# A change to a kernel

A Trainium2 kernel in Tile. Each change is traced through the code before it is run; then its result is given, and at the end why.

## The inputs

From the reference program:

~~~python
D_MODEL = 1024
BATCH = 1
SEQ = 1024
DEPTH = 1
ROPE_THETA = 10000.0
RMS_EPS = 1e-6
NEG_INF = -1e30
MLA_HEADS = 8
MLA_Q_RANK = 256
MLA_KV_RANK = 128
MLA_NOPE_DIM = 64
MLA_ROPE_DIM = 32
MLA_V_DIM = 64
MLA_QK_DIM = MLA_NOPE_DIM + MLA_ROPE_DIM
MLA_WIDTH = MLA_HEADS * MLA_V_DIM
Q_BLOCK = 128
DIL_CONFIGS = ((128, 1), (512, 4), (2048, 16))
DIL_GROUPS = len(DIL_CONFIGS)
DIL_HEADS_PER_GROUP = 8
DIL_HEAD_DIM = 64
DIL_HEADS = DIL_GROUPS * DIL_HEADS_PER_GROUP
DIL_QKV_WIDTH = DIL_HEADS * DIL_HEAD_DIM
DIL_WIDTH = DIL_HEADS_PER_GROUP * DIL_HEAD_DIM
IN_SPLITS = (MLA_Q_RANK, MLA_KV_RANK, MLA_ROPE_DIM, MLA_WIDTH,
             DIL_QKV_WIDTH, DIL_QKV_WIDTH, DIL_QKV_WIDTH, DIL_WIDTH,
             D_MODEL, D_MODEL)
IN_WIDTH = sum(IN_SPLITS)
kernel_name = "hybrid_mla_dilated_gated_encoder"
_drawn_inputs = setup_inputs
def setup_inputs(seed: int = 0) -> dict:
    key = jax.random.key(seed)
    ks = jax.random.split(key, 14)
    f32 = jnp.float32
    def normal(k, shape, fan_in):
        return jax.random.normal(k, shape, f32) * fan_in ** -0.5
    def gain(k, shape):
        return 1.0 + 0.02 * jax.random.normal(k, shape, f32)
    x = jax.random.normal(ks[0], (BATCH, SEQ, D_MODEL), f32)
    positions = jnp.broadcast_to(jnp.arange(SEQ, dtype=jnp.int32)[None, :], (BATCH, SEQ))
    return {
        "x": x,
        "positions": positions,
        "attn_norm_g": gain(ks[1], (DEPTH, D_MODEL)),
        "w_in": normal(ks[2], (DEPTH, D_MODEL, IN_WIDTH), D_MODEL),
        "b_gate": 0.02 * jax.random.normal(ks[3], (DEPTH, 2 * D_MODEL), f32),
        "mla_q_norm_g": gain(ks[4], (DEPTH, MLA_Q_RANK)),
        "mla_kv_norm_g": gain(ks[5], (DEPTH, MLA_KV_RANK)),
        "w_uq": normal(ks[6], (DEPTH, MLA_Q_RANK, MLA_HEADS * MLA_QK_DIM), MLA_Q_RANK),
        "w_ukv": normal(ks[7], (DEPTH, MLA_KV_RANK, MLA_HEADS * (MLA_NOPE_DIM + MLA_V_DIM)), MLA_KV_RANK),
        "w_o_mla": normal(ks[8], (DEPTH, MLA_WIDTH, D_MODEL), MLA_WIDTH),
        "w_o_dil": normal(ks[9], (DEPTH, DIL_WIDTH, D_MODEL), DIL_WIDTH),
        "w_out": normal(ks[10], (DEPTH, D_MODEL, D_MODEL), D_MODEL),
        "final_norm_g": gain(ks[11], (D_MODEL,)),
    }
def setup_inputs(seed=0):
    import zlib
    import numpy as np
    out = dict(_drawn_inputs(seed))
    spreads = {}
    factors = {'attn_norm_g': 8.0,
     'b_gate': 21.74,
     'mla_q_norm_g': 8.0,
     'mla_kv_norm_g': 8.0,
     'final_norm_g': 8.012}
    for name, (base, spread) in spreads.items():
        noise = np.random.default_rng([zlib.crc32(name.encode()), seed]).standard_normal(out[name].shape)
        drawn = base * np.exp(spread * noise) if base else spread * noise
        out[name] = __import__('jax').numpy.asarray(drawn.astype(out[name].dtype))
    for name, factor in factors.items():
        out[name] = (out[name] * factor).astype(out[name].dtype)
    return out
~~~

## The kernel

This version passes the check below. Parts that the changes do not touch are left out, as marked.

~~~python
from contextlib import ExitStack
import numpy as np
import concourse.bacc as bacc
import concourse.bass as bass
import concourse.tile as tile
from concourse import mybir
from concourse.bass_utils import run_bass_kernel_spmd
F32 = mybir.dt.float32
F32R = mybir.dt.float32r
I32 = mybir.dt.int32
AF = mybir.ActivationFunctionType
ALU = mybir.AluOpType
AX = mybir.AxisListType
PSUM = bass.MemoryType.PSUM
DRAM = bass.MemoryType.DRAM
S = 1024
D = 1024
EPS = 1e-6
NEG = -8e30
MAGIC = 12582912.0
INV_2PI = 0.15915493667125702
C_2PI = (6.28125, 0.0019350051879882812, 3.019915981956753e-07, 2.5579538487363607e-12)
# ... lines 23 to 33 stand in the diff
ZG = (4, 5, 6, 7, 0, 1, 2, 3, *range(16, 24), *range(8, 16))
def run_all(gen):
    while True:
        try:
            next(gen)
        except StopIteration as e:
            return e.value
class Net:
# ... lines 42 to 44 left out
    def feed(self, n):
        self.owed += n
        while self.owed >= 1:
            self.owed -= 1
            if self.manual:
                next(self.fill, None)
                continue
            with self.tc.issue_after(self.anchor.ins):
                next(self.fill, None)
    def dma(self, out, in_):
        out, in_ = (x.bitcast(F32) if x.dtype == F32R else x for x in (out, in_))
        self.nc.sync.dma_start(out=out, in_=in_)
# ... lines 57 to 61 left out
    def split(self, raw, h, l, sub):
        self.nc.scalar.copy(out=h, in_=raw)
        sub.tensor_tensor(out=l, in0=raw, in1=h.bitcast(F32), op=ALU.subtract)
# ... lines 65 to 68 left out
    def wtile(self, src, wp=None, n=8, bufs=4, raw=None):
# ... lines 70 to 74 left out
        for k in range(0, n, 4):
# ... lines 76 to 78 left out
            self.split(raw[:, k:k + m], h[:, :m], l[:, :m], self.nc.gpsimd)
            w.append((h, l))
        return w
    def at(self, w, i):
        return tuple(x[:, i % 4] for x in w[i // 4])
    def proj_steps(self, w, half, pool):
        ps = pool.tile([128, 512], F32, name="pj")
        t = slice(half * 512, half * 512 + 512)
        for kc in range(8):
            self.mm3(ps, *self.at(w, kc), self.hTh[:, kc, t], self.hTl[:, kc, t], kc == 0, kc == 7)
            if kc < 7:
                yield
# ... lines 91 to 98 left out
        self.ident, self.ga, self.gq, self.hb, self.iv = c[:, 0:128], c[:, 128:136], c[:, 136:139], c[:, 139:155], c[:64, 155:156]
# ... lines 100 to 106 left out
        for _ in range(3):
# ... lines 108 to 127 left out
    def latent_proj(self, lp, wl, xp, pj):
# ... lines 129 to 135 left out
        for half in range(2):
            ps = [pj.tile([128, 512], F32, name="pj") for _ in range(4)]
# ... lines 138 to 148 left out
            for kc, t in todo:
                ts = slice(512 * half + 128 * t, 512 * half + 128 * t + 128)
# ... lines 151 to 160 left out
    def token_factors(self, xp, pp):
# ... lines 162 to 169 left out
        pt = pp.tile([128, 512], F32, name="pj")
# ... lines 171 to 222 left out
    def latents(self, up, lp, tp, pj):
# ... lines 224 to 226 left out
        for half in range(2):
# ... lines 228 to 242 left out
            for i in range(4):
                w = 128 if i < 3 else 64
                pt = pj.tile([128, 512], F32, name="pj")
# ... lines 246 to 265 left out
                ps = pj.tile([128, 512], F32, name="pj")
# ... lines 267 to 281 left out
                ps = pj.tile([128, 512], F32, name="pj")
# ... lines 283 to 288 left out
                ps = pj.tile([128, 512], F32, name="pj")
# ... lines 290 to 309 left out
            ps = pj.tile([128, 512], F32, name="pj")[:, :256]
# ... lines 311 to 335 left out
        for kc in range(4):
# ... lines 337 to 374 left out
        for kc in range(4):
            self.mm3(out, w[0][:, kc], w[1][:, kc], act[0][:, kc], act[1][:, kc], k < 4 and kc == 0, k in (1, 4, 5, 6) and kc == 3, skip=True)
    def block_steps(self, n, item, ps, tp):
# ... lines 378 to 381 left out
        def copied(i, x):
            tmp[i] = tp.tile([128, 512], F32, name="st_c", bufs=2)
            act.copy(out=tmp[i], in_=x)
# ... lines 385 to 387 left out
        add = lambda x, i: v.tensor_tensor(out=x, in0=x, in1=tmp[i], op=ALU.add)
# ... lines 389 to 397 left out
        _, g, quad, which = item
# ... lines 399 to 401 left out
        st = {}
# ... lines 403 to 408 left out
        def rope(half, pa, pb):
# ... lines 410 to 412 left out
            def sines():
                for i, x in enumerate((pb, pa)):
                    m.append(tp.tile([128, 512], F32, name=f"rope_m{i}"))
# ... lines 416 to 436 left out
        def low(half, o):
            if g < 2:
                for i in range(2):
                    x, y = views(half, i, o[i])
                    v.tensor_tensor(out=y[1], in0=x, in1=y[0].bitcast(F32), op=ALU.subtract)
# ... lines 442 to 458 left out
        put(11, lambda: low(0, (b, c)))
        put(12, lambda: high(1, (d, a)))
        put(12, lambda: store(0))
        put(12, lambda: low(1, (d, a)))
        put(13, lambda: store(1))
        return steps
    def blocks(self, items, tp, pp):
# ... lines 466 to 469 left out
        steps, ps = {}, {}
# ... lines 471 to 476 left out
        with self.tc.manual_schedule():
            for x in range(1, places + 14):
                n, k = divmod(x - 1, 7)
                j = x - 1
                if j < places:
                    if k == 0:
                        ps[n] = {c: pp.tile([128, 512], F32, name=f"st_{c}{n % 2}") for c in "abcd"}
# ... lines 484 to 499 left out
    def piece(self, src, j, half, zj, br, x, z):
# ... lines 501 to 504 left out
        self.split(x, br[0][:, j, c], br[1][:, j, c], self.nc.gpsimd)
    def fillers(self):
        nc, tc, a = self.nc, self.tc, self.a
        todo = [(j, half) for j in range(4) for half in range(2)]
        with tc.tile_pool(name="zt", reuse_waits="tile", bufs=2, side="right") as tp:
            z_tile = lambda: tp.tile([128, 512], F32, name="zg_z")
            t_tile = lambda: tp.tile([128, 512], F32, name="zg_t")
            tiles = ZG
            src = lambda n: a["wt"][T_ZM + tiles[n]]
            raw, ahead = self.raw, self.ahead
# ... lines 515 to 529 stand in the diff
                for half in range(2):
                    ps = self.pj.tile([128, 512], F32, name="pj")
                    t = slice(half * 512, half * 512 + 512)
                    for kc in range(8):
                        self.mm3(ps, *self.at(w, kc), self.hTh[:, kc, t], self.hTl[:, kc, t], kc == 0, kc == 7)
                        if half == 0 and kc == 0 and n + 2 < len(tiles):
# ... lines 536 to 551 stand in the diff
                    yield
            while todo:
                while not self.dil_done:
                    yield
# ... lines 556 to 558 left out
        right = lambda name, stack, bufs=1: stack.enter_context(tc.tile_pool(name=name, reuse_waits="tile", bufs=bufs, side="right"))
# ... lines 560 to 567 left out
        for dt in range(8):
            if dt % 2 == 0:
                w = self.wtile(a["wod"][dt // 2])
            for half in range(2):
                c = slice(512 * half, 512 * half + 512)
                t, ps = yield from self.o_proj(1, dt, half, w, dt % 2 * 4, range(4), self.brd, t_tile(), self.pj)
                m1[dt, half] = self.m1_pool.tile([128, 512], F32, name=f"m1_{dt}{half}")
                nc.vector.scalar_tensor_tensor(out=m1[dt, half], in0=t, scalar=1.0, in1=ps, op0=ALU.add, op1=ALU.mult)
# ... lines 576 to 578 left out
                yield
        while todo:
            while todo[0][0] >= self.mla_done:
                yield
            j, h2 = todo.pop(0)
            self.piece(self.ma, j, h2, j, self.brm, x_tile(), t_tile())
        for dt in range(8):
            if dt % 2 == 0:
                w = self.wtile(a["wom"][dt // 2], n=6)
            for half in range(2):
                c = slice(512 * half, 512 * half + 512)
                t, ps = yield from self.o_proj(0, dt, half, w, dt % 2 * 3, range(3), self.brm, t_tile(), self.pj)
                nc.vector.scalar_tensor_tensor(out=t, in0=t, scalar=1.0, in1=ps, op0=ALU.add, op1=ALU.mult)
                nc.gpsimd.tensor_tensor(out=m1[dt, half], in0=t, in1=m1[dt, half], op=ALU.add)
                self.early.append((half, dt))
                yield
                if self.stop:
                    return
    def o_proj(self, i, dt, half, w, w0, js, br, t, pp, w3=None):
        c = slice(512 * half, 512 * half + 512)
        ps = pp.tile([128, 512], F32, name="pj")
        self.dma(t, self.gt[8 * i + dt][:, c])
        for j in js:
            wh, wl = self.at(w3, dt) if j == 3 and w3 else self.at(w, w0 + j)
            self.mm3(ps, wh, wl, br[0][:, j, c], br[1][:, j, c], j == js[0], j == js[-1])
            if j < js[-1]:
                yield
        return t, ps
    def mla_attention(self, ap, pp):
        nc = self.nc
        v = nc.vector
        for pair in range(4):
            num = [self.bp.tile([128, 512], F32, name=f"num{i}") for i in range(2)]
            nm = ap.tile([128, 2, 8], F32, name="m_nm", bufs=2)
            den = ap.tile([128, 2, 8], F32, name="m_den", bufs=2)
            for hh in range(2):
                h = pair * 2 + hh
# ... lines 616 to 620 left out
                    self.dma(q[64 + 16 * c:80 + 16 * c], self.qr[c][16 * h:16 * h + 16])
                self.dma(k[0:64], self.kn[64 * h:64 * h + 64])
                self.dma(k[64:96], self.kp)
# ... lines 624 to 630 stand in the diff
                        qs = slice(128 * qb, 128 * qb + 128)
                        s = self.sp2.tile([128, S], F32, name="s_mla")
                        for kb in range(2):
                            ks = slice(512 * kb, 512 * kb + 512)
                            self.anchor = self.mm3(s[:, ks], q[:, 0, qs], q[:, 1, qs], k[:, 0, ks], k[:, 1, ks], True, True)
                        v.tensor_reduce(out=nm[:, hh, qb:qb + 1], in_=s, axis=AX.X, op=ALU.max, negate=True)
                        self.feed(FEED[0])
                        p = self.p_first.pop() if self.p_first else self.bp.tile([128, S], F32, name="p", bufs=3)
                        nc.scalar.activation(out=p, in_=s, func=AF.Exp, bias=nm[:, hh, qb:qb + 1], accum_out=den[:, hh, qb:qb + 1])
                        P.append(p)
                    if hh and u % 2:
                        r = self.mla_factors(pair, u // 2, den, ap, pp)
                    a_out = av[:, 256 * (u % 2):256 * (u % 2) + 256]
                    for cp in range(4):
                        pt = pp.tile([128, 512], F32, name="pt", bufs=NB_PT)
                        for c2 in range(2):
                            for b2 in range(2):
                                kc = cp * 2 + c2
                                o = c2 * 256 + b2 * 128
                                self.anchor = nc.tensor.transpose(pt[:, o:o + 128], P[b2][:, 128 * kc:128 * kc + 128], self.ident)
                        self.feed(FEED[1])
                        ph = ap.tile([128, 512], F32R, name="pt_h", bufs=2)
                        pl = ap.tile([128, 512], F32R, name="pt_l", bufs=2)
                        self.split(pt, ph, pl, v)
# ... lines 655 to 659 left out
                    if u % 2 == 1:
                        self.av_sum(av, num[u // 2][64 * hh:64 * hh + 64], ap)
                        if hh:
                            if pair == 3:
                                while self.brm is None:
                                    next(self.fill)
                            self.mla_finish(pair, u // 2, num, r, ap)
            self.mla_done = pair + 1
    def mla_factors(self, pair, half, den, ap, pp):
        nc = self.nc
        v = nc.vector
        d = ap.tile([128, 2, 4], F32, name="m_d", bufs=2)
        v.tensor_scalar(out=d, in0=den[:, :, 4 * half:4 * half + 4], scalar1=2.0, scalar2=None, op0=ALU.mult)
# ... lines 673 to 679 stand in the diff
        for hh in range(2):
            self.dma(r[64 * hh:64 * hh + 64], self.mr[pair, half, hh].partition_broadcast(64))
        return r
    def mla_finish(self, pair, half, num, r, ap):
# ... lines 684 to 690 left out
        z = ap.tile([128, 512], F32, name="bc", bufs=NB_BC)
        self.dma(z, self.zs[3][:, c])
        nc.gpsimd.tensor_tensor(out=z, in0=z, in1=r, op=ALU.mult)
        nc.vector.tensor_tensor(out=x, in0=x, in1=z, op=ALU.mult)
# ... lines 695 to 701 stand in the diff
            i0, i1 = view(i0), view(i1)
        nc.vector.tensor_tensor(out=out, in0=i0, in1=i1, op=ALU.add)
    def soft_block(self, s, mask, p, st, g, hh, b):
        nc = self.nc
        nm, den = st[:, g, 0, hh, b:b + 1], st[:, g, 1, hh, b:b + 1]
        nc.vector.tensor_tensor_reduce(out=p, in0=s, in1=mask, op0=ALU.add, op1=ALU.min, scale=-0.125, scalar=3e38, accum_out=nm)
        nc.scalar.activation(out=p, in_=p, func=AF.Exp, scale=-1.0, bias=nm, accum_out=den)
    def dil_head(self, pair, g, hh, st, nums, ap, dx, pp):
        nc = self.nc
        mm = nc.tensor.matmul
        h = 2 * pair + hh
        out = slice(64 * hh, 64 * hh + 64)
# ... lines 714 to 726 left out
        def unit(u):
            x = {}
            def scores():
# ... lines 730 to 737 stand in the diff
                    if g == 0:
                        qs, kb = slice(128 * b, 128 * b + 128), k[:, 128 * b:128 * b + 256]
                    else:
# ... lines 741 to 751 stand in the diff
                for n, (c, i) in enumerate(order):
                    nc.tensor.transpose(pt[:, 128 * n:128 * n + 128], x["p"][:, 256 * i + 128 * c:256 * i + 128 * c + 128], self.ident)
                if g == 0:
                    t0 = 128 * (u // 2 * 9 + 1 + 4 * (u % 2))
# ... lines 756 to 768 stand in the diff
                            r = y.rearrange("p (s q) -> p s q", q=128)[:, s0]
# ... lines 770 to 790 stand in the diff
        v = nc.vector
        mm = nc.tensor.matmul
        o = {}
        def load_qk():
            q = o["q"] = self.op.tile([128, 2, 8, 2, 64], F32, name="op_b", bufs=2)
            k = o["k"] = self.op.tile([128, 2, 8, 64], F32, name="op_a", bufs=2)
            for hh in range(2):
                h = 2 * pair + hh
                for e in range(2):
                    r, c = slice(64 * e, 64 * e + 64), slice(512 * e, 512 * e + 512)
                    nc.gpsimd.memset(q[r, hh, :, 1 - e], 0.0)
                    self.dma(q[r, hh, :, e], self.dq[2][h].rearrange("c r p t -> (c r) (p t)")[:, c].rearrange("r (b m) -> r b m", b=8))
                    self.dma(k[r, hh], self.dk[2][h].rearrange("c r p t -> (c r) (p t)")[:, c].rearrange("r (b m) -> r b m", b=8))
        def load_v():
            vz = o["v"] = self.op.tile([128, 16, 2, 64], F32, name="op_c", bufs=2)
            for hh in range(2):
                r, c = slice(64 * hh, 64 * hh + 64), slice(128 * pair + 64 * hh, 128 * pair + 64 * hh + 64)
                nc.gpsimd.memset(vz[r, :, 1 - hh], 0.0)
                self.dma(vz[r, :, hh], self.dv[2].rearrange("(j u) x -> j u x", u=16)[:, :, c])
        def unit(u):
# ... lines 811 to 827 stand in the diff
                    c = slice(128 * i, 128 * i + 128)
# ... lines 829 to 848 stand in the diff
        for pair in range(4):
            st, nums = {}, {}
            for g in range(2):
                for hh in range(2):
                    items.append(self.dil_head(pair, g, hh, st, nums, ap, dx, pp))
            items.append(self.dil_classes(pair, st, nums, ap, dx, pp))
            ends[len(items) - 1] = self.combine(pair, st, nums, ap, dx, pp)
        for n, it in enumerate(items):
            for k, x in enumerate(it[2]):
                units.append((*x, n if k == len(it[2]) - 1 else None))
        for it in items[:2]:
            it[0]()
# ... lines 861 to 888 stand in the diff
        nc = self.nc
        v = nc.vector
        o = {}
# ... lines 892 to 898 left out
            if g == 0:
                return w
            return w.rearrange("p h (m c) -> p h m c", c=DIL[g])
# ... lines 902 to 908 stand in the diff
            sn = o["sn"] = dx.tile([16, 3, 4, 64], F32, name="c_sn", bufs=1)
            for g in range(3):
                n = DIL[g]
                src = self.sd[pair, g].rearrange("a h t -> (a h t)")
                self.dma(sn[:, g].rearrange("p q (c m) -> p (q c) m", c=n), src.rearrange("(y x m) -> x y m", y=4 * n, x=16))
        def differences():
            w = o["w"] = dx.tile([16, 4, 2, 64], F32, name="c_w", bufs=1)
# ... lines 916 to 918 left out
            for g in range(3):
                v.tensor_tensor(out=wv(g, g), in0=wv(3, g), in1=nat(0, g), op=ALU.subtract)
        def exponents():
            nc.scalar.activation(out=o["w"][:, 0:3], in_=o["w"][:, 0:3], func=AF.Exp)
        def factors():
            w = o["w"]
            dd = o["d"] = dx.tile([16, 3, 2, 64], F32, name="c_d", bufs=1)
            for g in range(3):
                x = dd[:, g] if g == 0 else dd[:, g].rearrange("p h (m c) -> p h m c", c=DIL[g])
                v.tensor_tensor(out=x, in0=wv(g, g), in1=nat(1, g), op=ALU.mult)
            v.tensor_tensor(out=dd[:, 0], in0=dd[:, 0], in1=dd[:, 1], op=ALU.add)
            v.tensor_tensor(out=dd[:, 0], in0=dd[:, 0], in1=dd[:, 2], op=ALU.add)
        def quotients():
# ... lines 932 to 937 left out
        def spread(half, gs):
            c = slice(512 * half, 512 * half + 512)
            for g in gs:
                r = o[g, half] = ap.tile([128, 512], F32, name="bc", bufs=NB_BC)
                for h in range(2):
                    self.dma(r[64 * h:64 * h + 64], self.rr[pair, 2 * g + h, c].partition_broadcast(64))
        def weighted(half, gs):
            c = slice(512 * half, 512 * half + 512)
            for g in gs:
                v.tensor_tensor(out=nums[g][:, c], in0=nums[g][:, c], in1=o[g, half], op=ALU.mult)
                if g:
# ... lines 949 to 957 stand in the diff
        with tc.tile_pool(name="w3", reuse_waits="tile", bufs=1) as w3p, tc.tile_pool(name="wo", reuse_waits="tile", bufs=1) as wp, tc.tile_pool(name="mg", reuse_waits="tile", bufs=1) as mp:
            w3 = self.wtile(a["wom3"], wp=w3p, bufs=2)
            oh = wp.tile([128, 8, D], F32R, name="wout_h")
# ... lines 961 to 966 left out
            for half in range(2):
                left = [dt for dt in range(8) if (half, dt) not in order]
                a1, a2 = ([dt for dt in left if early(half, dt) == e] for e in (False, True))
                order += [(half, x) for _, x in sorted([((i + .5) / len(y), x) for y in (a1, a2) for i, x in enumerate(y)])]
# ... lines 971 to 973 left out
            for half, dt in order:
                c = slice(512 * half, 512 * half + 512)
                t = mp.tile([128, 512], F32, name="gate", bufs=5)
                if not early(half, dt):
                    if dt // 2 not in w:
                        w[dt // 2] = self.wtile(a["wom"][dt // 2], n=6)
                    t, ps = run_all(self.o_proj(0, dt, half, w[dt // 2], dt % 2 * 3, range(4), self.brm, t, pp, w3))
                else:
                    t, ps = run_all(self.o_proj(0, dt, half, None, 0, [3], self.brm, t, pp, w3))
                v.scalar_tensor_tensor(out=t, in0=t, scalar=1.0, in1=ps, op0=ALU.add, op1=ALU.mult)
                nc.gpsimd.tensor_tensor(out=t, in0=t, in1=self.m1[dt, half], op=ALU.add)
                mh[dt, half] = self.m1_pool.tile([128, 512], F32R, name=f"m1_{dt}{half}")
                self.split(t, mh[dt, half], ml[:, dt, c], v)
# ... lines 987 to 989 left out
                self.split(raw, oh[:, kc, cs], ol[:, kc, cs], v)
            self.brm_pool.close()
            with tc.tile_pool(name="fin", reuse_waits="tile", bufs=2) as tp:
# ... lines 993 to 995 left out
                for t in range(8):
                    ts = slice(128 * t, 128 * t + 128)
                    x = tp.tile([128, D], F32, name="x_res")
                    self.dma(x, a["x"][ts, :])
# ... lines 1000 to 1002 left out
                    for i, (lo, hi) in enumerate(zip(cuts, cuts[1:])):
                        cs = slice(lo, hi)
                        ps = pp.tile([128, 512], F32, name="pj")[:, :hi - lo]
                        for n, kc in enumerate(done[t // 4]):
                            self.mm3(ps, mh[kc, t // 4][:, 128 * (t % 4):128 * (t % 4) + 128], ml[:, kc, ts], oh[:, kc, cs], ol[:, kc, cs], n == 0, n == 7)
                        v.scalar_tensor_tensor(out=x[:, cs], in0=ps, scalar=0.5, in1=x[:, cs], op0=ALU.mult, op1=ALU.add)
                        nc.scalar.activation(out=y[:, cs], in_=x[:, cs], func=AF.Square, accum_out=ss[:, i:i + 1])
                        nc.gpsimd.tensor_tensor(out=x[:, cs], in0=x[:, cs], in1=gf[:, cs], op=ALU.mult)
                        if i == 0:
                            v.tensor_scalar(out=ss[:, 0:1], in0=ss[:, 0:1], scalar1=0.5 / D, scalar2=0.5 * EPS, op0=ALU.mult, op1=ALU.add)
                        else:
                            v.scalar_tensor_tensor(out=ss[:, i:i + 1], in0=ss[:, i:i + 1], scalar=0.5 / D, in1=ss[:, i - 1:i], op0=ALU.mult, op1=ALU.add)
# ... lines 1015 to 1017 left out
                    self.dma(a["out"][ts, 512:D], y[:, 512:D])
                    self.dma(a["out"][ts, 0:512], y[:, 0:512])
    def run(self):
        tc, nc = self.tc, self.nc
        with ExitStack() as ctx:
# ... lines 1023 to 1030 left out
            self.zs, self.gt = dt("s_zs", (8, 128, S)), dt("s_gt", (16, 128, S))
            self.ma, self.da = dt("s_ma", (4, 128, S)), dt("s_da", (4, 128, S))
            self.mr, self.sd, self.rr = dt("s_mr", (4, 2, 2, 512)), dt("s_sd", (4, 3, 2, 2, S)), dt("s_rr", (4, 6, S))
            cp = ctx.enter_context(tc.tile_pool(name="const", reuse_waits="tile", bufs=1))
# ... lines 1035 to 1040 left out
            self.wp = ctx.enter_context(tc.tile_pool(name="wp", reuse_waits="tile", bufs=2, side="right"))
            hp = self.ht_pool.enter_context(tc.tile_pool(name="ht", reuse_waits="tile", bufs=1, side="right"))
            self.R = hp.tile([128, S], F32, name="R")
            self.hTh = hp.tile([128, 8, S], F32R, name="hT_h")
            self.hTl = hp.tile([128, 8, S], F32R, name="hT_l")
            with tc.tile_pool(name="wpx", reuse_waits="tile", bufs=2, side="right") as self.wpx, tc.tile_pool(name="cosd", reuse_waits="tile", bufs=1, side="right") as dpool, ExitStack() as sums:
                with tc.tile_pool(name="pj_a", reuse_waits="tile", bufs=NB_A, space=PSUM) as pj, tc.tile_pool(name="dvp", reuse_waits="tile", bufs=3, side="right") as vp:
                    with tc.tile_pool(name="lp", reuse_waits="tile", bufs=1) as lp, tc.tile_pool(name="pj_l", reuse_waits="tile", bufs=8 - NB_A, space=PSUM) as pl:
                        with tc.tile_pool(name="wl", reuse_waits="tile", bufs=1) as wl, tc.tile_pool(name="xp", reuse_waits="tile", bufs=3) as xp:
                            self.latent_proj(lp, wl, xp, pj)
# ... lines 1051 to 1057 left out
                        with tc.tile_pool(name="cosm", reuse_waits="tile", bufs=1) as mpool, tc.tile_pool(name="up", reuse_waits="tile", bufs=1) as lp:
# ... lines 1059 to 1061 left out
                            with tc.tile_pool(name="lt", reuse_waits="tile", bufs=2) as tp:
                                self.latents(up, lp, tp, pl)
                            self.dil_v(0, 0, vp, pj)
                            self.dil_v(0, 1, vp, pj)
                    sp = sums.enter_context(tc.tile_pool(name="sums", reuse_waits="tile", bufs=1))
                    with tc.tile_pool(name="bs", reuse_waits="tile", bufs=1) as tp:
                        self.block_sums(sp, tp)
                        self.dil_v(1, 0, vp, pj)
                    for g, quad in ((1, 1), (2, 0), (2, 1)):
                        self.dil_v(g, quad, vp, pj)
                    for x in (self.cos_d, self.sin_d):
                        for half in range(2):
                            c = slice(512 * half, 512 * half + 512)
                            nc.gpsimd.tensor_tensor(out=x[:, c], in0=x[:, c], in1=self.R[:, c], op=ALU.mult)
# ... lines 1076 to 1081 left out
                with tc.tile_pool(name="dt", reuse_waits="tile", bufs=1, side="right") as tp, tc.tile_pool(name="st", reuse_waits="tile", bufs=1, space=PSUM) as pp:
                    self.blocks([(T_QK + (g * 2 + quad) * 4 + which * 2, g, quad, which) for quad in range(2) for g in range(3) for which in range(2)], tp, pp)
            at = ExitStack()
            pp = ctx.enter_context(tc.tile_pool(name="at", reuse_waits="tile", bufs=1, space=PSUM))
            self.dil_done, self.mla_done, self.brm, self.early, self.stop = False, 0, None, [], False
            self.manual, self.whole = True, False
# ... lines 1088 to 1094 stand in the diff
                    with tc.manual_schedule():
# ... lines 1096 to 1106 stand in the diff
                    self.dil_done = True
                    self.mla_attention(ap, pp)
                    self.stop = True
                    for _ in self.fill:
                        pass
            at.close()
            with tc.tile_pool(name="yo", reuse_waits="tile", bufs=5, space=PSUM) as py:
                self.output(py)
            self.end_pools.close()
def _layout(inputs):
# ... lines 1117 to 1121 left out
    tiles = [416 + 128 * i + ar(128) for i in range(4)]
    tiles += [5536 + 128 * i + ar(128) for i in range(4)]
    tiles += [6048 + 128 * i + ar(128) for i in range(16)]
    for g in range(3):
        for quad in range(2):
            for base in (928, 2464):
                for c in range(2):
                    tiles.append(np.concatenate([base + (g * 8 + quad * 4 + j) * 64 + c * 32 + ar(32) for j in range(4)]))
# ... lines 1130 to 1140 left out
    mask = lambda m: f(np.where(m, np.float32(0), np.float32(NEG)).astype(np.float32))
# ... lines 1142 to 1148 left out
    return {
# ... lines 1150 to 1163 left out
        "masks": f(np.concatenate([mask(m).reshape(128, -1) for m in (m0, m1)], 1)),
# ... lines 1165 to 1176 left out
~~~

## The check

Each version is built for the chip and then run in the instruction-level simulator with its race detector on. The run must end, and the outputs must be finite and agree with the reference within bounds. A version can fail by a data race, a semaphore race, a deadlock, NaN or inf, wrong values, a read of memory that it has not written, or a refusal by the build. The simulator fills memory that was never written with NaN and refuses most reads of bytes that still belong to an earlier tile. Tile gives a tile its slot at its first write; tiles of one tag take their slots in the order in which the code first writes them, while other ready work may be reordered; a deadlock over slots is found when the kernel is built.

## Change 1, to the kernel above

~~~diff
--- before.py
+++ after.py
@@ -23,11 +23,11 @@
 PI_LO = 3.1415925
 QK_SCALE = float(np.float32(96.0 ** -0.5))
 FIRST_FEED = 19
-DIL_FEED = ((1.65, 1.6), (1.25, 1.2), (2.5, 2.5), (1.5, 1.5))
-FEED = (1.0, 1.0)
-NB_BC = 6
+DIL_FEED = (1.43, 1.43, 2.5, 2)
+FEED = (0.95, 0.95)
+NB_BC = 5
 NB_A = 6
-NB_S, NB_PT, NB_AV = 3, 2, 1
+NB_S, NB_PT, NB_AV = 2, 2, 1
 DIL = (1, 4, 16)
 T_ZM, T_QK = 0, 24
 LEAD = 5
@@ -515,15 +515,15 @@
             def after(i, half, ps):
                 z, t = z_tile(), t_tile()
                 c = slice(half * 512, half * 512 + 512)
-                nc.vector.tensor_tensor(out=z, in0=ps, in1=self.R[:, c], op=ALU.mult)
+                yield nc.vector.tensor_tensor(out=z, in0=ps, in1=self.R[:, c], op=ALU.mult)
                 if i < 8:
-                    nc.scalar.activation(out=t, in_=z, func=AF.Tanh, scale=0.5)
+                    yield nc.scalar.activation(out=t, in_=z, func=AF.Tanh, scale=0.5)
                     nc.gpsimd.tensor_tensor(out=t, in0=t, in1=z, op=ALU.mult)
-                    nc.gpsimd.tensor_tensor(out=t, in0=t, in1=z, op=ALU.add)
+                    yield nc.gpsimd.tensor_tensor(out=t, in0=t, in1=z, op=ALU.add)
                     self.dma(self.zs[i][:, c], t)
                 else:
-                    nc.scalar.activation(out=t, in_=z, func=AF.Tanh, scale=0.5, bias=self.hb[:, i - 8:i - 7])
-                    self.dma(self.gt[i - 8][:, c], t)
+                    yield nc.scalar.activation(out=t, in_=z, func=AF.Tanh, scale=0.5, bias=self.hb[:, i - 8:i - 7])
+                    yield self.dma(self.gt[i - 8][:, c], t)
             self.tail = None
             for n, i in enumerate(tiles):
                 w = ahead
@@ -536,16 +536,15 @@
                             raw.append(self.wload(src(n + 2)))
                         if half == 0 and kc == 4 and n + 1 < len(tiles):
                             ahead = self.wtile(None, raw=raw.pop(0))
-                        if kc == 0 and self.tail:
-                            self.tail()
-                            self.tail = None
+                        if kc % 2 == 0 and self.tail:
+                            next(self.tail, None)
                         self.whole = kc == 7
                         if kc < 7:
                             yield
                     if self.manual:
-                        self.tail = lambda i=i, half=half, ps=ps: after(i, half, ps)
+                        self.tail = after(i, half, ps)
                     else:
-                        after(i, half, ps)
+                        self.tail = run_all(after(i, half, ps))
                     if self.dil_done and todo:
                         j, h2 = todo.pop(0)
                         self.piece(self.da, j, h2, 4 + j, self.brd, z_tile(), t_tile())
@@ -624,7 +623,7 @@
                 self.dma(vv, self.mv.rearrange("(c p) x -> p c x", p=128)[:, :, 128 * h:128 * h + 128])
                 for u in range(4):
                     if u % 2 == 0:
-                        av = pp.tile([128, 512], F32, name="av", bufs=NB_AV)
+                        av = self.avp.tile([128, 512], F32, name="av2")
                     P = []
                     for b2 in range(2):
                         qb = u * 2 + b2
@@ -673,7 +672,7 @@
         v.reciprocal(out=d, in_=d)
         tp = pp.tile([128, 512], F32, name="pt", bufs=NB_PT)
         nc.tensor.transpose(tp[:8, :128], d.rearrange("p h b -> p (h b)"), self.ident)
-        ds = ap.tile([128, 512], F32, name="av_t", bufs=1)[:8, :128]
+        ds = ap.tile([128, 512], F32, name="av_t", bufs=2)[:8, :128]
         nc.scalar.copy(out=ds, in_=tp[:8, :128])
         self.dma(self.mr[pair, half].rearrange("h (b t) -> (h b) t", t=128), ds)
         r = ap.tile([128, 512], F32, name="bc", bufs=NB_BC)
@@ -695,7 +694,7 @@
         self.split(x, self.brm[0][:, 3, c], self.brm[1][:, 3, c], nc.vector)
     def av_sum(self, av, out, ap, view=None):
         nc = self.nc
-        t = ap.tile([128, 512], F32, name="av_t", bufs=1)[:64]
+        t = ap.tile([128, 512], F32, name="av_t", bufs=2)[:64]
         nc.scalar.copy(out=t, in_=av[64:128])
         i0, i1 = av[0:64], t
         if view is not None:
@@ -730,8 +729,7 @@
                 q, k = o["q"], o["k"]
                 if "st" not in st:
                     st["st"] = dx.tile([128, 3, 2, 2, 8], F32, name="d_st", bufs=2)
-                s = self.sp.tile([128, 512], F32, name="s_ps", bufs=NB_S)
-                p = x["p"] = dx.tile([128, 512], F32, name="p", bufs=3)
+                s = x["s"] = self.sp.tile([128, 512], F32, name="s_ps", bufs=NB_S)
                 for i in range(2):
                     b = u * 2 + i
                     c = slice(256 * i, 256 * i + 256)
@@ -741,11 +739,19 @@
                         qs, kb = slice(512 * i + 128 * u, 512 * i + 128 * u + 128), k[:, :S].rearrange("p (x r m) -> p r x m", x=2, r=4)[:, u]
                     mm(s[:, c], q[:, 0, qs], kb, start=True, stop=False)
                     mm(s[:, c], q[:, 1, qs], kb, start=False, stop=True)
+            def maxima():
+                p = x["p"] = dx.tile([128, 512], F32, name="p", bufs=3)
                 for i in range(2):
                     b = u * 2 + i
                     c = slice(256 * i, 256 * i + 256)
                     mask = self.mask0[1 if b == 0 else 2 if b == 7 else 0] if g == 0 else self.mask1[i]
-                    self.soft_block(s[:, c], mask, p[:, c], st["st"], g, hh, b)
+                    nc.vector.tensor_tensor_reduce(out=p[:, c], in0=x["s"][:, c], in1=mask, op0=ALU.add, op1=ALU.min, scale=-0.125, scalar=3e38, accum_out=st["st"][:, g, 0, hh, b:b + 1])
+            def exponentials():
+                for i in range(2):
+                    b = u * 2 + i
+                    p = x["p"][:, 256 * i:256 * i + 256]
+                    nm, den = (st["st"][:, g, y, hh, b:b + 1] for y in range(2))
+                    nc.scalar.activation(out=p, in_=p, func=AF.Exp, scale=-1.0, bias=nm, accum_out=den)
             def transposes():
                 pt = pp.tile([128, 512], F32, name="pt", bufs=NB_PT)
                 order = ((0, 0), (1, 0), (0, 1), (1, 1)) if g == 0 else ((0, 0), (0, 1), (1, 0), (1, 1))
@@ -756,13 +762,17 @@
                     x["t"] = [y[:, t0:t0 + 512] for y in self.pt0]
                 else:
                     x["t"] = [ap.tile([128, 512], F32R, name=f"pt_{c}", bufs=2) for c in "hl"]
-                self.split(pt, *x["t"], nc.vector)
+                x["pt"] = pt
+                nc.scalar.copy(out=x["t"][0], in_=pt)
+            def low():
+                h, l = x["t"]
+                nc.vector.tensor_tensor(out=l, in0=x["pt"], in1=h.bitcast(F32), op=ALU.subtract)
             def values():
                 vv = o["v"]
                 if g == 0:
                     if u % 2 == 0:
                         return
-                    av = pp.tile([128, 512], F32, name="av", bufs=NB_AV)
+                    av = o["av"] = self.avp.tile([128, 512], F32, name="av2", bufs=2)
                     z = u // 2 * 9
                     for c, (w, s0) in enumerate(((0, slice(z + 1, z + 10, 8)), (0, slice(z + 2, z + 4)), (1, slice(z + 4, z + 6)), (2, slice(z + 6, z + 8)), (2, slice(z, z + 9, 8)))):
                         for n, y in enumerate(self.pt0):
@@ -770,21 +780,28 @@
                             mm(av[:, 128 * w:128 * w + 256], vv[:, 2 * u - 2 + c], r, start=c == 0 and n == 0, stop=c == 4 and n == 1, skip_group_check=True)
                 else:
                     if u % 2 == 0:
-                        o["av"] = pp.tile([128, 512], F32, name="av", bufs=NB_AV)
+                        o["av"] = self.avp.tile([128, 512], F32, name="av2", bufs=2)
                     av = o["av"]
                     for c in range(2):
                         for n, y in enumerate(x["t"]):
                             mm(av[:, 256 * (u % 2):256 * (u % 2) + 256], vv[:, 2 * u + c], y[:, 256 * c:256 * c + 256], start=c == 0 and n == 0, stop=c == 1 and n == 1)
+            def copied():
+                if u % 2:
+                    t = x["av"] = o["av"], ap.tile([128, 512], F32, name="av_t", bufs=2)[:64]
+                    nc.scalar.copy(out=t[1], in_=t[0][64:128])
+            def result():
                 if u % 2 == 0:
                     return
                 if g not in nums:
                     nums[g] = dx.tile([128, S], F32, name="num", bufs=4)
+                y = x["av"][0][0:64], x["av"][1]
                 if g == 0:
-                    self.av_sum(av, nums[g][out, 512 * (u // 2):512 * (u // 2) + 512], ap)
+                    n = nums[g][out, 512 * (u // 2):512 * (u // 2) + 512]
                 else:
-                    nv = nums[g][out].rearrange("p (m r) -> p r m", r=4)
-                    self.av_sum(av, nv[:, u - 1:u + 1], ap, lambda y: y.rearrange("p (r m) -> p r m", r=2))
-            return scores, transposes, values
+                    n = nums[g][out].rearrange("p (m r) -> p r m", r=4)[:, u - 1:u + 1]
+                    y = [z.rearrange("p (r m) -> p r m", r=2) for z in y]
+                nc.vector.tensor_tensor(out=n, in0=y[0], in1=y[1], op=ALU.add)
+            return scores, maxima, exponentials, transposes, low, values, copied, result
         return load_qk, load_v, [(g, *unit(u)) for u in range(4)]
     def dil_classes(self, pair, st, nums, ap, dx, pp):
         nc = self.nc
@@ -811,17 +828,20 @@
             x = {}
             b4 = slice(4 * u, 4 * u + 4)
             def scores():
-                nm, den = (st["st"][:, 2, i].rearrange("p h b -> p b h") for i in range(2))
                 s = self.sp.tile([128, 512], F32, name="s_ps", bufs=NB_S)
-                s4 = s.rearrange("p (b h m) -> p b h m", b=4, h=2)
+                s4 = x["s"] = s.rearrange("p (b h m) -> p b h m", b=4, h=2)
                 for i in range(4):
                     for hh in range(2):
                         mm(s4[:, i, hh], o["q"][:, hh, 4 * u + i].rearrange("p e m -> p (e m)"), o["k"][:, hh, 4 * u + i], start=True, stop=True)
+            def maxima():
+                s4 = x["s"]
+                nm = st["st"][:, 2, 0].rearrange("p h b -> p b h")
                 v.tensor_reduce(out=nm[:, b4], in_=s4, axis=AX.X, op=ALU.max, negate=True)
                 p = x["p"] = dx.tile([128, 512], F32, name="p", bufs=3)
                 p4 = x["p4"] = p.rearrange("p (b h m) -> p b h m", b=4, h=2)
                 v.tensor_tensor(out=p4, in0=s4, in1=nm[:, b4].unsqueeze(3).to_broadcast([128, 4, 2, 64]), op=ALU.add)
-                nc.scalar.activation(out=p, in_=p, func=AF.Exp, scale=0.125)
+            def exponentials():
+                nc.scalar.activation(out=x["p"], in_=x["p"], func=AF.Exp, scale=0.125)
             def transposes():
                 pt = pp.tile([128, 512], F32, name="pt", bufs=NB_PT)
                 for i in range(4):
@@ -829,20 +849,22 @@
                     nc.tensor.transpose(pt[:, c], x["p"][:, c], self.ident)
                 ph = x["t"] = ap.tile([128, 512], F32, name="pt_h", bufs=2)
                 nc.scalar.copy(out=ph, in_=pt)
-                nm, den = (st["st"][:, 2, i].rearrange("p h b -> p b h") for i in range(2))
+            def low():
+                den = st["st"][:, 2, 1].rearrange("p h b -> p b h")
                 v.tensor_reduce(out=den[:, b4], in_=x["p4"], axis=AX.X, op=ALU.add)
                 if u:
                     v.tensor_scalar(out=st["st"][:, 2, 0], in0=st["st"][:, 2, 0], scalar1=0.125, scalar2=None, op0=ALU.mult)
             def values():
-                av = pp.tile([128, 512], F32, name="av", bufs=NB_AV)
+                av = x["av"] = self.avp.tile([128, 512], F32, name="av2", bufs=2)
                 for i in range(8):
                     c = slice(64 * i, 64 * i + 64)
                     mm(av[:, c], o["v"][:, 8 * u + i].rearrange("p h d -> p (h d)"), x["t"][:, c], start=True, stop=True)
+            def result():
                 if 2 not in nums:
                     nums[2] = dx.tile([128, S], F32, name="num", bufs=4)
                 nv = nums[2].rearrange("p (j c) -> p c j", c=16)
-                v.tensor_copy(nv[:, 8 * u:8 * u + 8], av.rearrange("p (c j) -> p c j", c=8))
-            return scores, transposes, values
+                v.tensor_copy(nv[:, 8 * u:8 * u + 8], x["av"].rearrange("p (c j) -> p c j", c=8))
+            return scores, maxima, exponentials, transposes, low, values, lambda: None, result
         return load_qk, load_v, [(2, *unit(u)) for u in range(2)]
     def dil_attention(self, ap, dx, pp):
         items, units, ends = [], [], {}
@@ -861,28 +883,34 @@
             it[1]()
         later = {}
         N = len(units)
-        for t in range(-2, N + 10):
-            if t == -2:
-                for _ in range(FIRST_FEED):
-                    next(self.fill)
-            if 0 <= t < N:
-                units[t][2]()
+        def do(k, what):
+            if 0 <= k < N:
+                units[k][1 + what]()
+        for _ in range(FIRST_FEED):
+            next(self.fill)
+        for t in range(-2, N + 11):
             g = units[min(max(t, 0), N - 1)][0] if t <= N else 3
-            self.feed(DIL_FEED[g][0])
+            do(t, 3)
+            do(t + 2, 0)
+            do(t + 2, 1)
+            do(t, 4)
             if t + 2 < N:
-                _, scores, _, _, last = units[t + 2]
-                scores()
+                last = units[t + 2][-1]
                 if last is not None and last + 2 < len(items):
                     items[last + 2][0]()
-            self.feed(DIL_FEED[g][1])
+            self.feed(DIL_FEED[g])
+            do(t - 2, 6)
+            do(t + 2, 2)
+            do(t - 2, 7)
+            self.feed(DIL_FEED[g])
+            do(t - 1, 5)
             if 1 <= t <= N:
-                last = units[t - 1][4]
-                units[t - 1][3]()
+                last = units[t - 1][-1]
                 if last is not None:
                     if last + 2 < len(items):
                         items[last + 2][1]()
                     for k, f in ends.get(last, {}).items():
-                        later.setdefault(t + k, []).append(f)
+                        later.setdefault(t + 1 + k, []).append(f)
             for f in later.pop(t, []):
                 f()
     def combine(self, pair, st, nums, ap, dx, pp):
@@ -902,7 +930,7 @@
         def statistics():
             tp = pp.tile([128, 512], F32, name="pt", bufs=NB_PT)
             nc.tensor.transpose(tp[:96, :128], st["st"].rearrange("p g a h b -> p (g a h b)"), self.ident)
-            ts = ap.tile([128, 512], F32, name="av_t", bufs=1)[:96, :128]
+            ts = ap.tile([128, 512], F32, name="av_t", bufs=2)[:96, :128]
             nc.scalar.copy(out=ts, in_=tp[:96, :128])
             self.dma(self.sd[pair].rearrange("g a h (b t) -> (g a h b) t", t=128), ts)
         def by_token():
@@ -949,9 +977,9 @@
                     nc.gpsimd.tensor_tensor(out=nums[0][:, c], in0=nums[0][:, c], in1=nums[g][:, c], op=ALU.add)
             if half and 2 in gs:
                 self.dma(self.da[pair], nums[0])
-        return {0: statistics, 1: by_token, 3: differences, 4: lambda: (exponents(), factors()), 5: quotients,
-                6: lambda: (spread(0, range(3)), spread(1, range(3))),
-                8: lambda: weighted(0, range(3)), 9: lambda: weighted(1, range(3))}
+        return {-1: statistics, 0: by_token, 3: differences, 4: lambda: (exponents(), factors()), 5: quotients,
+                6: lambda: (spread(0, range(3)), spread(1, (0, 1))),
+                7: lambda: (weighted(0, (0, 1)), spread(1, (2,))), 8: lambda: (weighted(0, (2,)), weighted(1, (0,))), 9: lambda: weighted(1, (1, 2))}
     def output(self, pp):
         nc, a, tc = self.nc, self.a, self.tc
         v = nc.vector
@@ -1088,7 +1116,7 @@
             self.fill = self.fillers()
             with tc.tile_pool(name="op", reuse_waits="tile", bufs=1) as self.op, tc.tile_pool(name="ap", reuse_waits="tile", bufs=1) as ap:
                 with tc.tile_pool(name="dx", reuse_waits="tile", bufs=1) as dx, tc.tile_pool(name="at_s", reuse_waits="tile", bufs=1, space=PSUM) as self.sp, \
-                        tc.tile_pool(name="pj_b", reuse_waits="tile", bufs=2, space=PSUM) as self.pj:
+                        tc.tile_pool(name="pj_b", reuse_waits="tile", bufs=2, space=PSUM) as self.pj, tc.tile_pool(name="av_b", reuse_waits="tile", bufs=2, space=PSUM) as self.avp:
                     self.pt0 = [dx.tile([128, 19 * 128], F32R, name=f"pt0_{c}") for c in "hl"]
                     for x in self.pt0:
                         nc.gpsimd.memset(x.bitcast(F32).rearrange("p (s q) -> p s q", q=128)[:, 0:19:9], 0.0)
@@ -1096,11 +1124,10 @@
                         self.dil_attention(ap, dx, pp)
                         while not self.whole:
                             next(self.fill)
-                        if self.tail:
-                            self.tail()
-                            self.tail = None
-                        self.manual = False
+                        run_all(self.tail)
+                        self.manual, self.tail = False, None
                 self.pj = at.enter_context(tc.tile_pool(name="pj_c", reuse_waits="tile", bufs=1, space=PSUM))
+                self.avp = at.enter_context(tc.tile_pool(name="av_c", reuse_waits="tile", bufs=NB_AV, space=PSUM))
                 with tc.tile_pool(name="brd", reuse_waits="tile", bufs=1) as self.bp, tc.tile_pool(name="at_s2", reuse_waits="tile", bufs=2, space=PSUM) as self.sp2:
                     self.p_first = [self.bp.tile([128, S], F32, name="p", bufs=3)]
                     self.brd = [self.bp.tile([128, 4, S], F32R, name=f"brd_{c}") for c in "hl"]
~~~

### Trace

1. The hunks, in diff order.
- Constants: `DIL_FEED` becomes four scalars, `FEED` 0.95, `NB_BC` 6 to 5, `NB_S` 3 to 2.
- `after` becomes a generator (tags `zg_z`, `zg_t`; PSUM `pj`). The filler loop steps it at even `kc`.
- MLA `av` moves to `self.avp`, tag `av2`.
- `av_t` goes from 1 to 2 slots in `mla_factors`, `av_sum` and `statistics`.
- `dil_head` units split from 3 into 8 callables: `s_ps`, `p`, `pt`, `pt_h/l`, `av2`, `av_t`, `num`. `dil_classes` gets the same split.
- The `dil_attention` loop gets new stage offsets and range.
- The `combine` table has new keys and splits.
- `run` gains pools `av_b` (2) and `av_c` (`NB_AV`), and drains the tail with `run_all`.

2. PSUM banks. Dilated phase: `pt` 2, `s_ps` 2, `pj_b` 2, `av_b` 2, total 8. MLA phase: `pt` 2, `pj_c` 1, `av_c` 1, and `s_mla` is [128,1024] fp32 = 2 banks × 2 = 4, total 8. Output: `pt` 2 plus `yo` 5 = 7. Every printed `name="av"` use in `pp` is replaced. All three phases fit in the 8 banks.

3. SBUF. In `ap`, `bc` loses one 2 KiB tile and `av_t` gains one of 2 KiB: net 0. `dx` keeps `p` at 3 and `num` at 4. No growth.

4. Tuple indices. A unit is `(g, scores, maxima, exponentials, transposes, low, values, copied, result, last)`. `do(k, what)` reads `1 + what`, so 0 is scores, 3 transposes, 4 low, 5 values, 6 copied, 7 result. `units[...][-1]` is `last`. Both return statements carry eight entries; the classes put `lambda: None` at copied. All indices match.

5. First trips.
- t=-2: scores(0), maxima(0), then exponentials(0). `do(t,3)` with -2 is skipped.
- t=-1: the same three for unit 1.
- t=0: transposes(0), scores(2), maxima(2), low(0), exponentials(2).
- t=1: transposes(1), scores(3), maxima(3), low(1), exponentials(3), values(0).
- t=2: transposes(2), scores(4), maxima(4), low(2), then copied(0), exponentials(4), result(0), values(1).

Each name is written before it is read: `x["s"]`, `x["p"]`, `x["t"]`, `x["pt"]`, `o["av"]`, `x["av"]`. `st["st"]` is made in the scores of a head, before any maxima.

6. Does the third slot of `p` suffice under `manual_schedule`? At trip t, maxima(t+2) takes a slot. Unit t is still needed by the class `low`, which reads `x["p4"]` afterwards, and unit t+1 is waiting. Unit t-1 had its last read in low(t-1), one trip earlier. Live: t, t+1, t+2. Exactly three, with the release already emitted.

7. `s_ps` with 2: scores(t+2) and its only reader maxima(t+2) are adjacent, so two are ample. `pt`: read by the scalar copy and by `low` in the same trip; `statistics` takes one at the end of a trip, when no other is pending. `pt_h/l`: taken at t, read by values at t+1. transposes(t) comes after values(t-2), emitted at t-1. Two live.

8. `av2` and the shared `o["av"]`. Group 1: values(u=0) takes A at trip k+1 and values(u=1) fills its other half at k+2. copied and result of u=1 run at k+3 through `do(t-2, ...)`, and only then does `do(t-1, 5)` of u=2 replace `o["av"]`. The order inside the trip saves it. Group 0 takes one at odd u, and the intervening even unit returns. Classes keep `x["av"]` per unit. In `result`, `y[0]` is PSUM and `y[1]` is the SBUF `av_t`, so only one PSUM input, which is the limit the Trainium skill's PSUM page sets for VectorE.

9. `pt0` reuse. u=0..3 write slots 1–4, 5–8, 10–13, 14–17. values(u=1) reads 0..9 after u=2's copy into 10–13: disjoint. values(u=3) reads 9..18 after the next head's u=0 copy into 1–4: disjoint. The next write to 10–13 is two trips later. The accumulation flags are unchanged, one start per bank for group 0; group 1's second start clears bits but not the first half's data, and nothing adds there later.

10. Statistics. N = 4·18 = 72. With L the last unit of a pair, registration is at t=L+1 and execution at L+2+k. k=-1 gives L+1, inserted before `later.pop(t, [])`, so it does run. It needs den of unit L, written by low(L) at trip L, and the 0.125 scaling, done in the same place after maxima of both class units. All present. Last pair: L=71, k=9 gives 82, and `range(-2, 83)` includes it.

11. `bc` with 5 slots. k=6 takes 3+2=5. k=7: `weighted(0,(0,1))` frees two, then `spread(1,(2,))` takes one. k=8 uses (2, half 0) and (0, half 1); k=9 uses (1, half 1) and (2, half 1). Each (g, half) is spread once and weighted once, g=0 before the additions into `nums[0]`. The store under `if half and 2 in gs` fires only at k=9, when everything is summed.

12. `num` with 4 slots. nums[2] of the old pair is complete at L+2, before weighting at L+9. The new pair's nums[0] is first needed by unit L+2 at trip L+4: the fourth slot. Its nums[1] is needed by unit L+10 at trip L+12. The old tiles are finished at the end of L+11. One trip of margin, and the release precedes the request.

13. Loads. `load_qk` of item last+2 follows `do(t+2,0)`; `load_v` follows values(t-1). Both overwrite only after the final reader of the older item was emitted.

14. The tail generator. For i<8, four `next` calls at kc 0,2,4,6 do multiply, tanh, the gpsimd pair, then the DMA and the end. For i≥8 the third does the DMA and the fourth ends it. So it is complete before kc=7 replaces it. The `pj` slot of half n is read at kc=0 of half n+1, before half n+2 asks for it. `zg_z`/`zg_t`: one generation ends before the next begins.

15. Could the fillers run past their 384 steps in manual mode, or leave `self.tail` None for `run_all`? Feeds: 19 + 66·2.86 + 9·5 + 10·4 ≈ 293, and `while not self.whole` rounds to 296 = 37 halves. The tail is a fresh generator then, and `run_all` does it whole. Afterwards `manual` is False and `self.tail = run_all(...)` stores None. Eleven halves remain, enough for the eight `todo` pieces.

16. MLA phase. `av2` from a one-slot pool is taken at even u and closed by `av_sum` at odd u, the same life as before. 192·0.95 ≈ 182 feeds still arrive, and `while self.brm is None` covers lateness. Where `brm` is made, and the body of `quotients`, are left out.

17. Weighing. No fault was found. The riskiest new access is nums[1] of the next pair taking an old `num` slot in `result`; it is closed by `9: lambda: weighted(1, (1, 2))` at L+11 against trip L+12. Second is `o["av"]`, closed by `do(t - 2, 6)` standing before `do(t - 1, 5)`. The forecast is a pass.

Verdict before the run: it passes the check (chance of passing: 88 in 100).

### Result

The version passed the check.

## Why change 1 passed

A near version deadlocked:

~~~text
DeadlockException: Deadlock detected!
Tile num_6231 (needed by I-6232, InstTensorTensor from kernel.py::803) is waiting for a slot of tag 'num' (without tag= or offset=, a tile's tag is its name) of pool 'dx' (bufs=4); all of that tag's slots are held by num_5078, num_5412, num_5723, num_5859.
Tile av2_6332 (needed by I-6333, InstMatmult from kernel.py::787) is waiting for a slot of tag 'av2' (without tag= or offset=, a tile's tag is its name) of pool 'av_b' (bufs=2); all of that tag's slots are held by av2_6154, av2_6236.
If the tiles on a line above must be live at the same time, raise bufs= for their tag or give some of them another tag.
[cut]
~~~

From that version to this one:

~~~diff
--- before.py
+++ after.py
@@ -980,5 +980,5 @@
         return {-1: statistics, 0: by_token, 3: differences, 4: lambda: (exponents(), factors()), 5: quotients,
                 6: lambda: (spread(0, range(3)), spread(1, (0, 1))),
-                8: lambda: (weighted(0, (0, 1)), spread(1, (2,))), 9: lambda: (weighted(0, (2,)), weighted(1, (0,))), 10: lambda: weighted(1, (1, 2))}
+                7: lambda: (weighted(0, (0, 1)), spread(1, (2,))), 8: lambda: (weighted(0, (2,)), weighted(1, (0,))), 9: lambda: weighted(1, (1, 2))}
     def output(self, pp):
         nc, a, tc = self.nc, self.a, self.tc
~~~

The place that decides is tag `num` in `dx`, with `bufs=4`. A pair has 18 units. If L is its last, its three `num` tiles stay held until their weighting, and the next pair's `nums[0]` takes the fourth slot in trip L+4. The next `nums[1]` is first written by `result` of unit L+10 in trip L+12.

Callbacks are filed under `later.setdefault(t + 1 + k, [])` with t = L+1, so key k runs in trip L+2+k. Key 9, `9: lambda: weighted(1, (1, 2))`, runs at the end of L+11, one trip early enough.

The near version had `10: lambda: weighted(1, (1, 2))`. That runs in L+12, but `for f in later.pop(t, []):` stands after `do(t - 2, 7)`. The request therefore precedes, in the manually scheduled order, the instructions that free a slot. The message fits: `num_6231`, needed by an `InstTensorTensor`, waits while four `num` tiles hold the slots, likely three old ones and the new `nums[0]`. The `av2` line is likely a consequence, since `result` also reads and frees `av2`.

The deciding rule is from the message and check text: a tile needs a free slot at its first write. The trip order is from the code.

The trace in hindsight. The forecast was right. Step 12 decided it: request in L+12, old tiles finished at the end of L+11, "One trip of margin". The near run confirms that using this margin up deadlocks. Step 10's L=71 case recounts: 72+1+9 = 82, the last trip of `range(-2, N + 11)`. With key 10 the last callback would fall on 83 and be skipped (not run). Step 15's count holds: 19 + 188.76 + 45 + 40 = 292.76, below 296. The pass settles in the simulator the open points at `quotients` and the making of `brm`, which step 16 left as unprinted. Nothing here was run on a chip.

To carry over. When a change delays stages or callbacks in a manually scheduled loop, compute for each tag the trip, and the place within it, of the last use that frees a slot and of the next first write. Check the last callback against the end of the loop's range too.
